# A change to a kernel

A Trainium2 kernel in raw Bass. Each change is traced through the code before it is run; then its result is given, and at the end why.

## The inputs

From the reference program:

~~~python
D_MODEL = 1024
BATCH = 1
SEQ = 512
DEPTH = 1
CHUNK = 64
N_HEADS = 8
HEAD_DIM = 64
D_ATTN = N_HEADS * HEAD_DIM
LEFT_CHUNKS = 8
BAND = (LEFT_CHUNKS + 1) * CHUNK
REL_CLIP = 128
N_REL = 2 * REL_CLIP + 1
D_CONV = D_MODEL // 2
CONV_W = 31
N_BRANCH = 2
D_IN = 2 * D_CONV + 3 * D_ATTN + N_BRANCH * D_MODEL
PEER_HEADS = 8
PEER_NKEYS = 128
PEER_N = PEER_NKEYS * PEER_NKEYS
PEER_DQ = 256
PEER_DH = PEER_DQ // 2
PEER_TOPK = 16
PEER_BLOCK = 128
EPS = 1e-6
NEG_INF = -1e30
kernel_name = 'hybrid_conv_chunkattn_peer_adaln'
_drawn_inputs = setup_inputs
def setup_inputs(seed: int = 0) -> dict:
    key = jax.random.key(seed)
    ks = jax.random.split(key, 24)
    f32 = jnp.float32
    def nrm(k, shape, scale):
        return jax.random.normal(k, shape, f32) * scale
    L, D = DEPTH, D_MODEL
    return {
        'x': nrm(ks[0], (BATCH, SEQ, D), 1.0),
        'c': nrm(ks[1], (BATCH, D), 1.0),
        'w_ada': nrm(ks[2], (L, D, 6 * D), 0.5 * D ** -0.5),
        'b_ada': nrm(ks[3], (L, 6 * D), 0.02),
        'norm1_g': 1.0 + nrm(ks[4], (L, D), 0.1),
        'norm2_g': 1.0 + nrm(ks[5], (L, D), 0.1),
        'w_in': nrm(ks[6], (L, D, D_IN), D ** -0.5),
        'conv_dw': nrm(ks[7], (L, CONV_W, D_CONV), CONV_W ** -0.5),
        'conv_b': nrm(ks[8], (L, D_CONV), 0.02),
        'conv_ln_g': 1.0 + nrm(ks[9], (L, D_CONV), 0.1),
        'conv_ln_b': nrm(ks[10], (L, D_CONV), 0.02),
        'w_conv_out': nrm(ks[11], (L, D_CONV, D), D_CONV ** -0.5),
        'q_norm_g': 1.0 + nrm(ks[12], (L, HEAD_DIM), 0.1),
        'k_norm_g': 1.0 + nrm(ks[13], (L, HEAD_DIM), 0.1),
        'rel_bias': nrm(ks[14], (L, N_HEADS, N_REL), 0.5),
        'w_attn_out': nrm(ks[15], (L, D_ATTN, D), D_ATTN ** -0.5),
        'w_out': nrm(ks[16], (L, D, D), D ** -0.5),
        'peer_wq': nrm(ks[17], (L, D, PEER_HEADS * PEER_DQ), D ** -0.5),
        'peer_keys': nrm(ks[18], (L, PEER_HEADS, 2, PEER_NKEYS, PEER_DH), PEER_DH ** -0.5),
        'peer_u': nrm(ks[19], (L, PEER_N, D), D ** -0.5),
        'peer_v': nrm(ks[20], (L, PEER_N, D), PEER_HEADS ** -0.5),
    }
def setup_inputs(seed=0):
    import zlib
    import numpy as np
    out = dict(_drawn_inputs(seed))
    spreads = {}
    factors = {'b_ada': 4.096,
     'norm1_g': 4.14,
     'norm2_g': 2.697,
     'conv_b': 8.0,
     'conv_ln_g': 4.216,
     'conv_ln_b': 23.077,
     'q_norm_g': 8.0,
     'k_norm_g': 8.0,
     'rel_bias': 4.995}
    for name, (base, spread) in spreads.items():
        noise = np.random.default_rng([zlib.crc32(name.encode()), seed]).standard_normal(out[name].shape)
        drawn = base * np.exp(spread * noise) if base else spread * noise
        out[name] = __import__('jax').numpy.asarray(drawn.astype(out[name].dtype))
    for name, factor in factors.items():
        out[name] = (out[name] * factor).astype(out[name].dtype)
    return out
~~~

## The kernel

This version passes the check below. Parts that the changes do not touch are left out, as marked.

~~~python
from contextlib import ExitStack
import numpy as np
import concourse.bass as bass
from concourse import mybir
ACT = mybir.ActivationFunctionType
ALU = mybir.AluOpType
AX = mybir.AxisListType
F32 = mybir.dt.float32
F32R = mybir.dt.float32r
U32 = mybir.dt.uint32
P = 128
T = 512
D = 1024
DC = D // P
TT = T // P
EPS = 1e-6
HEADS = 8
HD = 64
CHUNK = 64
TAPS = 31
CC = 4
PH = 8
TOPK = 16
NKEY = 128
LOWEST = -3.0e38
MASKED = -1e30
RING = 4
COL = {}
_at = 0
for _name, _n in (("b_ada", 6 * DC), ("g1", DC), ("g2", DC), ("dw", CC * TAPS), ("conv_b", CC),
                  ("ln_g", CC), ("ln_b", CC), ("qg", 1), ("kg", 1)):
    COL[_name] = (_at, _n)
    _at += _n
PAR_COLS = _at
GLU0, QK0, V0, MIX0 = 0, 8, 16, 20
MIX = []
for _m in range(DC):
    MIX += [("gate", _m, 0), ("gate", _m, 1)]
    if _m == 1:
        MIX += [("out", 0), ("out", 1)]
    if _m > 1:
        MIX += [("out", _m)]
WOUT0 = MIX0 + len(MIX)
WQ0 = WOUT0 + DC
FRONT = WQ0 + 2 * PH
SLABS = NKEY
VBASE = FRONT + SLABS
UNITS = VBASE + SLABS
TB = 32
SC = 5
LAG = 3
ND = T - P
DT = ND // P
GT = DT
PICKS = PH * TOPK
TOPK_UNITS = 20
MAP_UNITS = 4 * TT
G_FIRST = 40
G_UNITS = 8
G_TURNS = ND // (2 * TB)
G_LAST = G_FIRST + G_TURNS * G_UNITS
POOL_FIRST, POOL_LAST = WQ0 + 2, FRONT + G_FIRST + 2
assert TOPK_UNITS + MAP_UNITS < G_FIRST and G_LAST < SLABS
G_DOTS = 12
DOTS_A = G_TURNS * G_DOTS
LATE_TURNS = (SLABS - G_LAST) // 8 - 1
assert DOTS_A + LATE_TURNS * 12 + 8 == PICKS
ACT_HOTS = (1, 3, 4, 6, 7)
C_RING = 8
C_LEAD = 3
ADA = 6 * DC
ADA_FIRST = 2 * DC
def block_program(nc, w_front, w_ada, c_d, par_d, const_d, selt_d, x_d, toep_d, keys_d, u_d, v_d, u_rows_d, g_d, a_d, x2_d, out_d):
    ctx = ExitStack()
    with ctx:
        def sb(name, shape, dt=F32):
            return ctx.enter_context(nc.sbuf_tensor("sb_" + name, shape, dt))
        def sem(name):
            return ctx.enter_context(nc.semaphore(name))
        w_hi = sb("w_hi", [P, RING, 1024], F32R)
        w_lo = sb("w_lo", [P, RING, 1024], F32R)
        act_hi = sb("act_hi", [P, DC, T], F32R)
        act_lo = sb("act_lo", [P, DC, T], F32R)
        mix_hi = sb("mix_hi", [P, DC, T], F32R)
        mix_lo = sb("mix_lo", [P, DC, T], F32R)
        stage = sb("stage", [P, RING, 1024])
        x = sb("x", [P, DC, T])
        wide = sb("wide", [P, DC, T])
        par = sb("par", [P, PAR_COLS])
        const = sb("const", [P, 6 * P])
        htok = sb("htok", [P, D])
        selt = htok[0:16, :]
        mod = sb("mod", [P, ADA])
        small = sb("small", [P, 160])
        scr = sb("scr", [P, 13952])
        ident = const[:, 0:P]
        ones = const[:, P:2 * P]
        iota = const[:, 2 * P:3 * P]
        sel = const[:, 3 * P:4 * P].rearrange("p (m c) -> p m c", c=16)
        niota = const[:, 5 * P:6 * P]
        iota16 = const[:, 4 * P:4 * P + 16]
        def col(name, i=0, n=1):
            return par[:, COL[name][0] + i:COL[name][0] + i + n]
        def at(off, shape):
            n = int(np.prod(shape))
            v = scr[:, off:off + n]
            if len(shape) == 2:
                return v.rearrange("p (a b) -> p a b", b=shape[1])
            if len(shape) == 3:
                return v.rearrange("p (a b c) -> p a b c", b=shape[1], c=shape[2])
            return v
        vtok = at(0, [TT, 512])
        y = at(2048, [CC, T])
        U_W = TAPS - 1 + T
# ... lines 115 to 130 left out
        IJW = 3
        wf = wide[:, :, :].rearrange("p a b -> p (a b)")
        def wat(off, n):
            return wf[:, off:off + n]
# ... lines 135 to 163 left out
        bank = [ctx.enter_context(nc.psum_tensor(f"bank{b}", [P, 512], F32)) for b in range(8)]
        SB = bank[0:4]
        STAT, XB = bank[1], (bank[2], bank[3])
        UB = bank[4:8]
# ... lines 168 to 181 left out
        w_round = sem("w_round")
        w_split = sem("w_split")
# ... lines 184 to 225 left out
        ijt_ok = sem("ijt_ok")
        ijt_cp = sem("ijt_cp")
        hot_ok = sem("hot_ok")
        g_ok = sem("g_ok")
# ... lines 230 to 234 left out
        ht_ok = sem("ht_ok")
        ht_cp = sem("ht_cp")
        x2_out = sem("x2_out")
        x2_in = sem("x2_in")
        idx_ok = sem("idx_ok")
        col_ok = sem("col_ok")
        row_in = [sem(f"row_in{i}") for i in range(4)]
        dot_ok = sem("dot_ok")
        d4_ok = sem("d4_ok")
        g3_ok = sem("g3_ok")
# ... lines 245 to 249 left out
        def sums_read(n):
            if n < QK0:
                return (sig_ok if n % 2 == 0 else u_ok), n // 2 + 1
            if n < V0:
                return sq_ok, DC + n - QK0 + 1
            if n < MIX0:
                return v_ok, n - V0 + 1
            if n < WOUT0:
                kind = MIX[n - MIX0]
                return (m_ok, kind[1] + 1) if kind[0] == "out" else (sig_ok, CC + 2 * kind[1] + kind[2] + 1)
            return (x2_ok, n - WOUT0 + 1) if n < WQ0 else (qf_ok, n - WQ0 + 1)
        block = ctx.enter_context(nc.Block())
        @block.sync
        def _(sp):
            sp.dma_start(x[:, :, :], x_d.rearrange("c p t -> p c t")).then_inc(x_in, 16)
            def load(n, slot, src):
                if not isinstance(n, int) or n >= RING:
                    sp.wait_ge(w_split, n - RING + 1)
                return sp.dma_start(stage[:, slot, :], src.rearrange("a p n -> p (a n)"))
            def load_ada(n, k):
                if not isinstance(n, int) or n >= 4:
                    sp.wait_ge(ada_used, n - 3)
                src = w_ada[n:n + 1] if isinstance(n, int) else w_ada[bass.ds(n, 1)]
                sp.dma_start(ada[:, k, :], src.rearrange("a p n -> p (a n)")).then_inc(ada_in[k], 16)
            for n in range(4):
                load_ada(n, n)
            with sp.Fori(1, 3) as turn:
                for k in range(4):
                    load_ada(turn * 4 + k, k)
            for n in range(RING):
                slot = n
                load(n, slot, w_front[n:n + 1]).then_inc(w_in[slot], 16)
            for n in range(12, ADA_FIRST):
                load_ada(n, n % 4)
            with sp.Fori(1, FRONT // RING) as turn:
                for slot in range(RING):
                    load(turn * RING + slot, slot, w_front[bass.ds(turn * RING + slot, 1)]).then_inc(w_in[slot], 16)
            with sp.Fori(0, SLABS // RING) as turn:
                for slot in range(RING):
                    load(turn * RING + (FRONT + slot), slot, u_d[bass.ds(turn * RING + slot, 1)]).then_inc(w_in[slot], 16)
            def slab_load(k, s, first=False):
                if not first:
                    sp.wait_ge(c_mul, k * 4 - 4)
                for i in range(2):
                    sp.wait_ge(a_out[i], k * 32 + 32)
                sp.dma_start(gtile[:, s, :, :, :].rearrange("p b j t -> p b (j t)"),
                             g_d[:, :, bass.ds(k * 4 * TB, 4 * TB)].rearrange("b p n -> p b n")
                             ).then_inc(gt_in[s], 16)
                sp.dma_start(atile[:, s, :, :], a_d[bass.ds(k * 4, 4)].rearrange("a p t -> p a t")
                             ).then_inc(at_in[s], 16)
            for s in range(2):
                sp.wait_ge(gw_out[s], 16 * G_TURNS)
            slab_load(0, 0, True)
            def v_loads(half, s):
                for slot in range(RING):
                    load(half * RING + (VBASE + slot), slot, v_d[bass.ds(half * RING + slot, 1)]).then_inc(w_in[slot], 16)
                if s is not None:
                    slab_load(half + 1, s)
            v_loads(0, None)
            slab_load(1, 1, True)
            with sp.Fori(0, SLABS // RING // 2 - 1) as tt2:
                v_loads(tt2 * 2 + 1, 0)
                v_loads(tt2 * 2 + 2, 1)
            v_loads(SLABS // RING - 1, None)
            sp.dma_start(wide[:, :, :], x2_d.rearrange("c p t -> p c t")).then_inc(x2_in, 16)
            for m in range(DC):
                sp.wait_ge(fin_ok, m + 1)
                sp.dma_start(out_d[m], fin[:, m % 2, :]).then_inc(out_in[m % 2], 16)
            for i in range(2):
                sp.wait_ge(out_in[i], 16 * DC // 2)
        @block.gpsimd
        def _(pool):
            nc.gpsimd.memset(u[:, :, 0:TAPS - 1], 0.0).then_inc(msk_ok, 1)
            for h in range(HEADS):
                if h >= 2:
                    pool.wait_ge(sb_ok, TT * (h - 1))
                pool.dma_start(toep[:, h % 2, :], toep_d[:, h, :]).then_inc(toep_in[h % 2], 16)
                pool.wait_ge(toep_in[h % 2], 16 * (h // 2 + 1))
                nc.gpsimd.memset(toep[0:CHUNK, h % 2, T - CHUNK:T], MASKED).then_inc(msk_ok, 1)
            pool.wait_ge(o_ok, HEADS)
            for n in range(ADA_FIRST, ADA):
                if n >= ADA_FIRST + 2:
                    pool.wait_ge(ada_used, n - 1)
                pool.dma_start(ada2[:, n % 2, :], w_ada[n]).then_inc(ada2_in[n % 2], 16)
            pool.wait_ge(m_ok, DC)
            pool.dma_start(keys[:, :, :], keys_d).then_inc(keys_in, 16)
            def split_unit(n, slot):
                pool.wait_ge(w_round, n + 1)
                if isinstance(n, int):
                    pool.wait_ge(w_split, n)
                else:
                    pool.nop(nofuse=True)
                nc.gpsimd.tensor_tensor(w_lo[:, slot, :], stage[:, slot, :], w_hi[:, slot, :].bitcast(F32),
                                        ALU.subtract).then_inc(w_split, 1)
            for n in range(POOL_FIRST, WQ0 + 4):
                split_unit(n, n % RING)
            pool.wait_ge(a_pre, 2 * DC)
            pool.dma_start(x2_d.rearrange("c p t -> p c t"), x[:, :, :]).then_inc(x2_out, 16)
            with pool.Fori(WQ0 // RING + 1, POOL_LAST // RING - 1) as turn:
                for slot in range(RING):
                    split_unit(turn * RING + slot, slot)
            pool.wait_ge(x2_out, 16)
            pool.wait_ge(idx_ok, 1)
            def gather(which, k, b, table):
                nc.gpsimd.tensor_copy(idxc[:, b:b + 1], idx3[:, which, bass.ds(k, 1)]).then_inc(col_ok, 1)
                pool.wait_ge(col_ok, k + (which * PICKS + 1))
                pool.nop(nofuse=True)
                pool.indirect_dma_start(rows[:, b, :], None, table,
                                        bass.IndirectOffsetOnAxis(ap=idxc[:, b:b + 1], axis=0)
                                        ).then_inc(row_in[b], 16)
            for b in range(4):
                gather(0, b, b, u_rows_d)
            for n in range(POOL_LAST // RING * RING - RING, POOL_LAST):
                split_unit(n, n % RING)
            with pool.Fori(1, PICKS // 4) as t:
                for b in range(4):
                    pool.wait_ge(dot_ok, t * 4 + (b - 3))
                    gather(0, t * 4 + b, b, u_rows_d)
            v_rows_d = v_d.rearrange("j i d -> (j i) d")
            for b in range(4):
                pool.wait_ge(dot_ok, PICKS - 3 + b)
                gather(1, b, b, v_rows_d)
            def late_gathers(t):
                for b in range(4):
                    pool.wait_ge(acc_ok, t * 4 + (b - 2))
                    gather(1, t * 4 + b, b, v_rows_d)
            with pool.Fori(1, PICKS // 4) as t:
                late_gathers(t)
        def round_unit(act, n, slot):
            act.wait_ge(w_in[slot], 16 * (n // RING + 1) if isinstance(n, int) else n[1])
            nn = n if isinstance(n, int) else n[0]
            if not isinstance(n, int) or n >= RING:
                act.wait_ge(w_used, nn - RING + 1)
            nc.scalar.activation(w_hi[:, slot, :], stage[:, slot, :], ACT.Copy).then_inc(w_round, 1)
        @block.scalar
        def _(act):
            act.dma_start(par[:, :], par_d).then_inc(par_in, 16)
            act.dma_start(const[:, :], const_d).then_inc(par_in, 16)
            act.dma_start(selt, selt_d).then_inc(selt_in, 16)
            act.dma_start(cond, c_d.to_broadcast([P, D])).then_inc(cond_in, 16)
            act.wait_ge(cond_in, 16)
            nc.scalar.activation(cond, cond, ACT.Silu).then_inc(cond_ok, 1)
            act.wait_ge(x_in, 16)
            squares = 0
            def square(src, used):
                nonlocal squares
                if used > 0:
                    act.wait_ge(sq_used, used)
                nc.scalar.activation(sq[:, squares % 2, :], src, ACT.Square).then_inc(sq_ok, 1)
                squares += 1
            for m in range(DC):
                square(x[:, m, :], squares - 1)
            act.wait_ge(ms_ok, 1)
            nc.scalar.activation(rstd, rstd, ACT.Sqrt).then_inc(rt_ok, 1)
            for n in range(3):
                round_unit(act, n, n % RING)
            hi = 0
            def act_round(m, done):
                nonlocal hi
                act.wait_ge(a_pre, done + m + 1)
                nc.scalar.activation(act_hi[:, m, :], tmp[:, m % 2, :], ACT.Copy).then_inc(a_hi, 1)
                hi += 1
            for m in range(DC):
                act_round(m, 0)
            def evac(n):
                pb = UB[n % 4][:, :]
                act.wait_ge(w_used, n + 1)
                if n < QK0:
                    if n % 2 == 0:
                        i = n // 2
                        if i >= 2:
                            act.wait_ge(u_ok, i - 1)
                        nc.scalar.activation(tmp[:, i % 2, :], pb, ACT.Sigmoid).then_inc(sig_ok, 1)
                elif n < V0:
                    nc.scalar.activation(wide[:, n - QK0, :], pb, ACT.Copy).then_inc(qk_ok, 1)
                    square(pb, squares - 1)
# ... lines 426 to 473 left out
            def mix_evac(n):
                kind = MIX[n - MIX0]
                if kind[0] == "gate":
                    _, m, br = kind
                    act.wait_ge(w_used, n + 1)
                    if m >= 2:
                        act.wait_ge(m_ok, m - 1)
                    nc.scalar.activation(gate[:, 2 * (m % 2) + br, :], UB[n % 4][:, :], ACT.Sigmoid).then_inc(sig_ok, 1)
# ... lines 482 to 499 left out
            def merged_round(m):
                nonlocal hi
                if m == 0:
                    act.wait_ge(w_used, WOUT0 - 1)
                act.wait_ge(m_ok, m + 1)
                nc.scalar.activation(act_hi[:, m, :], wide[:, m, :], ACT.Copy).then_inc(a_hi, 1)
                hi += 1
            for m in range(DC):
                merged_round(m)
            for n in range(WOUT0, WQ0):
                m = n - WOUT0 - 1
                if m >= 0:
# ... lines 512 to 518 left out
            for m in range(DC):
                act_round(m, DC)
                if m % 4 == 3:
                    act.wait_ge(ht_ok, m + 1)
                    nc.scalar.activation(htok[:, (m - 3) * P:(m + 1) * P], XB[m // 4][:, :], ACT.Copy).then_inc(ht_cp, 1)
            def wq_evac(c):
                n = WQ0 + c
                act.wait_ge(w_used, n + 1)
                if c >= 2:
                    act.wait_ge(ks_ok, c - 1)
                nc.scalar.activation(qf[:, c % 2, :], UB[n % 4][:, :], ACT.Copy).then_inc(qf_ok, 1)
            def ks_evac(c):
                act.wait_ge(ks_ok, c + 1)
                nc.scalar.activation(scores[:, :, c, :], XB[c % 2][:, :].rearrange("p (t k) -> p t k", t=TT),
                                     ACT.Copy).then_inc(sc_ok, 1)
            for c in range(2 * PH):
                if c >= 1:
                    wq_evac(c - 1)
                round_unit(act, WQ0 + c + 3, (WQ0 + c + 3) % RING)
                if c >= 2:
                    ks_evac(c - 2)
# ... lines 540 to 542 left out
            def slab(t, per, b, first=False):
                q = t * per + b
                if not first:
                    k = (b - 1) % 4
                    act.wait_ge(w_used, q + FRONT)
                    if not isinstance(q, int) or q >= 3:
                        act.wait_ge(a_out[k % 2], (t * (per // 2) + (b - 1) // 2) * 16)
                    nc.scalar.activation(ga[:, k % 2, :], UB[k][:, 0:ND], ACT.Gelu).then_inc(ge_ok, 1)
                turns = t * (per // 4) + (FRONT // RING + 1 + (b + 3) // 4)
                round_unit(act, (q + (FRONT + 3), turns * 16), (b + 3) % RING)
                if not first:
                    act.wait_ge(ge_ok, q)
# ... lines 555 to 558 left out
            for q in range(TOPK_UNITS, G_FIRST):
# ... lines 560 to 565 left out
                tt, at_unit = divmod(q - TOPK_UNITS - 9, 4)
                if at_unit == 0 and 0 <= tt < DT:
                    act.wait_ge(ijt_ok, tt + 1)
                    for c in range(3):
                        nc.scalar.activation(ijt[:, c, tt * P:(tt + 1) * P], XB[tt % 2][:, c * P:(c + 1) * P],
                                             ACT.Copy, scale=-1.0 if c == 1 else 1.0).then_inc(ijt_cp, 1)
            def g_turn(it, first):
                n_hot = len(ACT_HOTS)
                for b in range(G_UNITS):
                    for c0 in range(0, n_hot, 2):
                        some = range(c0, min(c0 + 2, n_hot))
                        for c in some:
                            if not (first and b == 0):
                                act.wait_ge(g_ok, it * (2 * TB // 4) + (2 * b + ACT_HOTS[c] // 4 - 1))
                            jcol = ijt[:, 1, bass.ds(it * (2 * TB) + (8 * b + ACT_HOTS[c]), 1)]
                            if not (first and b == 0 and c < 2):
                                act.wait_ge(hotw_ok, it * (n_hot * G_UNITS) + (b * n_hot + c - 1))
                            nc.scalar.activation(zsq[:, (b * n_hot + c) % 2, :], iota, ACT.Square, bias=jcol
                                                 ).then_inc(z_ok, 1)
                        for c in some:
                            wcol = ijt[:, 2, bass.ds(it * (2 * TB) + (8 * b + ACT_HOTS[c]), 1)]
                            act.wait_ge(z_ok, it * (n_hot * G_UNITS) + (b * n_hot + c + 1))
                            nc.scalar.activation(hot[:, ACT_HOTS[c], 1, :], zsq[:, (b * n_hot + c) % 2, :], ACT.Relu,
                                                 scale=-4.0, bias=wcol).then_inc(hotw_ok, 1)
                    slab(it, G_UNITS, G_FIRST + b)
                    for j in (2 * b, 2 * b + 1):
                        s, o = divmod(4 * j, TB)
                        if o == 0 and not first:
                            act.wait_ge(gw_out[s], it * 16)
                        act.wait_ge(g_ok, it * (2 * TB // 4) + (j + 1))
                        nc.scalar.activation(gb[:, s, :, o:o + 4].rearrange("p j t -> p t j"),
                                             bank[j % 4][:, :].rearrange("p (t j) -> p t j", t=4),
                                             ACT.Copy).then_inc(g_cp, 1)
                        if o == TB - 4:
                            act.wait_ge(g_cp, it * (2 * TB // 4) + (j + 1))
                            act.dma_start(g_d[bass.ds(it * 2 + s, 1)].rearrange("a p n -> p (a n)"),
                                          gb[:, s, :, :].rearrange("p j t -> p (j t)")).then_inc(gw_out[s], 16)
            g_turn(0, True)
            with act.Fori(1, G_TURNS) as it:
                g_turn(it, False)
            with act.Fori(G_LAST // 4, SLABS // 4 - 1) as turn:
                for b in range(4):
                    slab(turn, 4, b)
            def coefficients(r, b):
                act.wait_ge(c_mul, r + 1)
                act.wait_ge(w_used, r + (VBASE - C_RING + 1))
                nc.scalar.activation(mix_hi[:, b % C_RING, 0:ND], cf[:, b % 2, :], ACT.Copy).then_inc(c_hi, 1)
            for b in range(4):
                slab(SLABS // 4 - 1, 4, b)
                if b:
                    coefficients(b - 1, b - 1)
                if b == 2:
                    act.wait_ge(d4_ok, PICKS // 4)
                    nc.scalar.activation(g3, dots, ACT.Gelu).then_inc(g3_ok, 1)
            def v_turn(t, last):
                for b in range(C_RING):
                    r = t * C_RING + b
                    if isinstance(t, int) and r == 0:
                        slab_end()
                    if not (last and b + 3 >= C_RING):
                        turns = t * 2 + (VBASE // RING + 1 + (b + 3) // 4)
                        round_unit(act, (r + (VBASE + 3), turns * 16), (b + 3) % RING)
                    if not (last and b + C_LEAD >= C_RING):
                        coefficients(r + C_LEAD, b + C_LEAD)
            def slab_end():
                act.wait_ge(w_used, VBASE)
                act.wait_ge(a_out[1], 16 * (SLABS // 2 - 1))
                nc.scalar.activation(ga[:, 1, :], UB[3][:, 0:ND], ACT.Gelu).then_inc(ge_ok, 1)
                act.wait_ge(ge_ok, SLABS)
                act.dma_start(a_d[SLABS - 1], ga[:, 1, :]).then_inc(a_out[1], 16)
            v_turn(0, False)
            with act.Fori(1, SLABS // C_RING - 1) as t:
# ... lines 638 to 640 left out
        def _(dve):
            count = {"step": 0}
            def link(ins):
                count["step"] += 1
                ins.then_inc(step, 1)
                dve.wait_ge(step, count["step"])
            def mark(ins):
                count["step"] += 1
                ins.then_inc(step, 1)
                return count["step"]
            def split_unit(n, slot):
                dve.wait_ge(w_round, n + 1)
                nc.vector.tensor_tensor(w_lo[:, slot, :], stage[:, slot, :], w_hi[:, slot, :].bitcast(F32),
                                        ALU.subtract).then_inc(w_split, 1)
            lo = 0
            def lo_part(dst, src, hi_ap):
                nonlocal lo
                dve.wait_ge(a_hi, lo + 1)
                nc.vector.tensor_tensor(dst, src, hi_ap.bitcast(F32), ALU.subtract).then_inc(a_lo, 1)
                lo += 1
            def ada_unit(n, src, by, arrived, value):
                dve.wait_ge(arrived, value)
                nc.vector.tensor_tensor_reduce(src, src, by, 1.0, 0.0, ALU.mult, ALU.add,
                                               mod[:, n:n + 1]).then_inc(ada_used, 1)
            def ada_rest(n):
                if n == ADA_FIRST:
                    dve.wait_ge(cond_ok, 2)
                ada_unit(n, ada2[:, n % 2, :], cond2, ada2_in[n % 2], 16 * ((n - ADA_FIRST) // 2 + 1))
            dve.wait_ge(par_in, 32)
            link(nc.vector.tensor_scalar(small[:, 40:41], col("qg"), HD ** -0.5, None, ALU.mult))
            def norm_scale(width):
                count["ms"] = count.get("ms", 0) + 1
                nc.vector.tensor_scalar(rstd, STAT[:, :], 1.0 / width, EPS, ALU.mult, ALU.add).then_inc(ms_ok, 1)
                dve.wait_ge(rt_ok, count["ms"])
                link(nc.vector.reciprocal(rstd, rstd))
            def modulated(a0, b0, w_first):
                for m in range(DC + 1):
# ... lines 678 to 687 left out
                    if m in (3, 5) and w_first is not None:
                        split_unit(w_first + (m - 3) // 2, (w_first + (m - 3) // 2) % RING)
            dve.wait_ge(cond_ok, 1)
            for n in range(ADA_FIRST - 4):
# ... lines 692 to 717 left out
            for n in range(MIX0):
                if n <= V0:
                    split_unit(n + 2, (n + 2) % RING)
                if n == V0:
                    split_unit(n + 3, (n + 3) % RING)
                j = n - 1
                if 0 <= j < QK0 and j % 2 == 1:
# ... lines 725 to 746 left out
            for n in range(MIX0, MIX0 + 3):
                split_unit(n, n % RING)
            def o_lo(pair):
                nonlocal lo
                dve.wait_ge(a_hi, lo + 1)
                nc.vector.tensor_tensor(mix_lo[:, CC + pair, :], UB[2 + pair % 2][:, :],
                                        mix_hi[:, CC + pair, :].bitcast(F32), ALU.subtract).then_inc(a_lo, 1)
                lo += 1
# ... lines 755 to 777 left out
            def merge(m):
                n = MIX0 + MIX.index(("out", m))
                dve.wait_ge(w_used, n + 1)
                dve.wait_ge(sig_ok, CC + 2 * m + 2)
                a = mark(nc.vector.tensor_tensor(gate[:, 2 * (m % 2), :], gate[:, 2 * (m % 2), :], UB[n % 4][:, :], ALU.mult))
                b = mark(nc.vector.tensor_tensor(gate[:, 2 * (m % 2) + 1, :], gate[:, 2 * (m % 2) + 1, :], XB[m % 2][:, :],
                                                 ALU.mult))
                dve.wait_ge(step, b)
                nc.vector.tensor_tensor(wide[:, m, :], gate[:, 2 * (m % 2), :], gate[:, 2 * (m % 2) + 1, :],
                                        ALU.add).then_inc(m_ok, 1)
# ... lines 788 to 792 left out
            for i in range(CC):
                nc.vector.tensor_tensor(y[:, i, :], y[:, i, :], rstd, ALU.subtract).then_inc(y_ok, 1)
            split_unit(MIX0 + 3, (MIX0 + 3) % RING)
            dve.wait_ge(sq_used, 2 * DC + CC)
            norm_scale(512)
            split_unit(MIX0 + 4, (MIX0 + 4) % RING)
            for i in range(CC):
                nc.vector.tensor_tensor(y[:, i, :], y[:, i, :], rstd, ALU.mult).then_inc(y_nrm, 1)
# ... lines 801 to 804 left out
            for n in range(MIX0 + 3, WOUT0):
                split_unit(n + 2, (n + 2) % RING)
                ada_rest(ADA_FIRST + n - MIX0)
                if MIX[n - 1 - MIX0][0] == "out":
# ... lines 809 to 818 left out
            link(nc.vector.tensor_tensor(small[:, 16:24], small[:, 16:24], col("g2", 0, DC), ALU.mult))
            for n in range(WOUT0, WQ0 + 1):
                if n < WQ0:
                    split_unit(n + 2, (n + 2) % RING)
                    ada_rest(ADA_FIRST + n - MIX0)
                m = n - 1 - WOUT0
# ... lines 825 to 834 left out
            def topk(tt, h):
# ... lines 836 to 838 left out
                last = {}
                for part in range(5):
                    for p in range(2):
                        s = scores[:, tt, 2 * h + p, :]
                        v, ix = sv[:, tt, 2 * h + p, :], si[:, tt, 2 * h + p, :]
                        if part:
                            dve.wait_ge(step, last[p])
                        if part == 0:
                            ins = nc.vector.max(v[:, 0:8], s)
                        elif part == 1:
                            ins = nc.vector.max_index(ix[:, 0:8], v[:, 0:8], s)
                        elif part == 2:
                            ins = nc.vector.match_replace(mr[:, p, :], v[:, 0:8], s, LOWEST)
                        elif part == 3:
                            ins = nc.vector.max(v[:, 8:16], mr[:, p, :])
                        else:
# ... lines 855 to 869 left out
                nc.vector.tensor_tensor(top[:, tt, :, :], top[:, tt, :, :],
                                        small[:, 80 + PH * tt:80 + PH * tt + PH].rearrange(
                                            "p (h o) -> p h o", o=1).to_broadcast([P, PH, TOPK]), ALU.subtract
                                        ).then_inc(tk_ok, 1)
            eq = hot16.rearrange("p (c r) -> p c r", r=TOPK)
            eq4 = hot16.rearrange("p (h k r) -> p h k r", h=PH, k=TOPK)
            def indices(at_, tt, part):
                pv = pos[:, tt, :, :].rearrange("p h k -> p (h k)")
                if part == 0:
                    mark(nc.vector.tensor_scalar(ranku[:, 0, :], pv, 4, None, ALU.logical_shift_right))
                    mark(nc.vector.tensor_scalar(ranku[:, 1, :], pv, 15, None, ALU.bitwise_and))
                    link(nc.vector.tensor_copy(sif, si[:, tt, :, :].rearrange("p c k -> p (c k)")))
                    link(nc.vector.tensor_copy(rank[:, :, :], ranku[:, :, :]))
                    if at_ >= 2:
                        dve.wait_ge(ijt_ok, at_ - 1)
                if part < 2:
                    link(nc.vector.tensor_tensor(eq, rank[:, part, :].rearrange("p (c o) -> p c o", o=1).to_broadcast(
                        [P, P, TOPK]), iota16.rearrange("p (o r) -> p o r", o=1).to_broadcast([P, P, TOPK]),
                        ALU.is_equal))
                if part < 2:
                    six = sif.rearrange("p (h two r) -> p h two r", h=PH, two=2)[:, :, part:part + 1, :]
                    link(nc.vector.tensor_tensor(eq4, eq4, six.to_broadcast([P, PH, TOPK, TOPK]), ALU.mult))
                    link(nc.vector.tensor_reduce(ijw[:, part, :], eq, AX.X, ALU.add))
                if part == 2:
                    dve.wait_ge(te_ok, TT)
                    e = top[:, tt, :, :]
                    link(nc.vector.tensor_reduce(small[:, 64:72], e, AX.X, ALU.add))
                    link(nc.vector.reciprocal(small[:, 72:80], small[:, 64:72]))
                    nc.vector.tensor_tensor(ijw[:, 2, :].rearrange("p (h k) -> p h k", h=PH), e,
                                            small[:, 72:80].rearrange("p (h o) -> p h o", o=1).to_broadcast(
                                                [P, PH, TOPK]), ALU.mult).then_inc(ijw_ok, 1)
                    dve.wait_ge(ijw_ok, at_ + 1)
                    if tt == GT:
                        mark(nc.vector.scalar_tensor_tensor(out=idx3[:, 0, :], in0=ijw[:, 0, :], scalar=float(NKEY),
                                                            in1=ijw[:, 1, :], op0=ALU.mult, op1=ALU.add))
                        mark(nc.vector.scalar_tensor_tensor(out=idx3[:, 1, :], in0=ijw[:, 1, :], scalar=float(NKEY),
                                                            in1=ijw[:, 0, :], op0=ALU.mult, op1=ALU.add))
                        link(nc.vector.tensor_copy(w3, ijw[:, 2, :]))
                        nc.vector.memset(small[:, 61:62], 0.0).then_inc(idx_ok, 1)
            for at_ in range(TT):
                for part in range(3):
                    indices(at_, (GT + at_) % TT, part)
            dve.wait_ge(ijt_cp, 3 * DT)
            dve.wait_ge(ht_cp, 2)
            def dot(k4, b):
                dve.wait_ge(row_in[b], (k4 + 1) * 16)
                nc.vector.tensor_tensor_reduce(rows[:, b, :], rows[:, b, :], htok[:, :], 1.0, 0.0, ALU.mult, ALU.add,
                                               dot4[:, b:b + 1]).then_inc(dot_ok, 1)
                if b == 3:
                    dve.wait_ge(dot_ok, k4 * 4 + 4)
                    nc.vector.tensor_copy(dots[:, bass.ds(k4 * 4, 4)], dot4).then_inc(d4_ok, 1)
                    dve.wait_ge(d4_ok, k4 + 1)
            dve.wait_ge(w_split, POOL_LAST)
            def g_turn(it, first):
                for b in range(G_UNITS):
                    split_unit(it * G_UNITS + (FRONT + G_FIRST + b + 2), (b + 2) % RING)
                    for t in range(8 * b, 8 * b + 8):
                        if t % 4 == 0 and not (first and t < 8):
                            dve.wait_ge(g_ok, it * (2 * TB // 4) + (t // 4 - 1))
                        icol, jcol, wcol = (ijt[:, c, bass.ds(it * (2 * TB) + t, 1)] for c in range(3))
                        nc.vector.tensor_scalar(hot[:, t % 8, 0, :], iota, icol, None, ALU.is_equal).then_inc(hot_ok, 1)
                        if t % 8 not in ACT_HOTS:
                            nc.vector.tensor_scalar(hot[:, t % 8, 1, :], niota, jcol, wcol, ALU.is_equal, ALU.mult
                                                    ).then_inc(hot_ok, 1)
                        if t % 16 in (3, 7, 11):
                            d = t // 16 * 3 + t % 16 // 4
                            dot(it * (G_DOTS // 4) + d // 4, d % 4)
            g_turn(0, True)
            with dve.Fori(1, G_TURNS) as it:
                g_turn(it, False)
            with dve.Fori(0, LATE_TURNS) as turn:
                for b in range(8):
                    split_unit(turn * 8 + (FRONT + G_LAST + b + 2), (b + 2) % RING)
                    for d in range(b * 3 // 2, (b + 1) * 3 // 2):
                        dot(turn * 3 + (DOTS_A // 4 + d // 4), d % 4)
            def multiply(r, t, b):
                s = b // 4 % 2
                if b % 4 == 0:
                    dve.wait_ge(gt_in[s], (t + (b // 8 + 1)) * 16)
                    dve.wait_ge(at_in[s], (t + (b // 8 + 1)) * 16)
                if not isinstance(r, int) or r >= 2:
                    dve.wait_ge(c_lo, r - 1)
                nc.vector.tensor_tensor(cf[:, b % 2, :].rearrange("p (b t) -> p b t", t=TB),
                                        atile[:, s, b % 4, :].rearrange("p (b t) -> p b t", t=TB),
                                        gtile[:, s, :, b % 4, :], ALU.mult).then_inc(c_mul, 1)
            def coef_lo(r, b):
                dve.wait_ge(c_hi, r + 1)
                nc.vector.tensor_tensor(mix_lo[:, b % C_RING, 0:ND], cf[:, b % 2, :],
                                        mix_hi[:, b % C_RING, 0:ND].bitcast(F32), ALU.subtract).then_inc(c_lo, 1)
            for b in range(4):
                split_unit(VBASE - 8 + b + 2, (b + 2) % RING)
                for d in (2 * b, 2 * b + 1):
                    dot(PICKS // 4 - 2 + d // 4, d % 4)
            for b in range(4):
                if b:
                    multiply(b - 1, 0, b - 1)
                split_unit(VBASE - 4 + b + 2, (b + 2) % RING)
                if b:
                    coef_lo(b - 1, b - 1)
            nc.vector.memset(acc, 0.0).then_inc(acc_ok, 1)
            dve.wait_ge(g3_ok, 1)
            link(nc.vector.tensor_tensor(w3, w3, g3, ALU.mult))
            def v_turn(t, last):
                for b in range(C_RING):
                    r = t * C_RING + b
                    more = not (last and b + C_LEAD >= C_RING)
                    if more:
                        multiply(r + C_LEAD, t, b + C_LEAD)
                    if not (last and b + 2 >= C_RING):
                        split_unit(r + (VBASE + 2), (b + 2) % RING)
                    if more:
                        coef_lo(r + C_LEAD, b + C_LEAD)
                    dve.wait_ge(row_in[b % 4], (t * 2 + (PICKS // 4 + b // 4 + 1)) * 16)
                    dve.wait_ge(acc_ok, r + 1)
                    nc.vector.scalar_tensor_tensor(out=acc, in0=rows[:, b % 4, :], scalar=w3[:, bass.ds(r, 1)],
                                                   in1=acc, op0=ALU.mult, op1=ALU.add).then_inc(acc_ok, 1)
            v_turn(0, False)
            with dve.Fori(1, SLABS // C_RING - 1) as t:
                v_turn(t, False)
            v_turn(SLABS // C_RING - 1, True)
            dve.wait_ge(x2_in, 16)
            for m in range(DC):
                dve.wait_ge(t3_ok, m + 1)
                if m >= 2:
                    dve.wait_ge(out_in[m % 2], 16 * (m // 2))
                nc.vector.scalar_tensor_tensor(out=fin[:, m % 2, :], in0=bank[m][:, :],
                                               scalar=mod[:, 5 * DC + m:5 * DC + m + 1], in1=wide[:, m, :],
                                               op0=ALU.mult, op1=ALU.add).then_inc(fin_ok, 1)
        @block.tensor
        def _(pe):
            sums = 0
            def sum_squares(m, n, lhs=None, out=None):
                nonlocal sums
                pe.wait_ge(sq_ok, sums + 1)
                nc.tensor.matmul(STAT[:, :] if out is None else out, ones if lhs is None else lhs,
                                 sq[:, sums % 2, :], start=(m == 0), stop=(m == n - 1)).then_inc(sq_used, 1)
                sums += 1
            def product(out, slot, dcs, rhs_hi, rhs_lo, col0=0):
                for i, dc in enumerate(dcs):
                    w = slice(col0 + dc * P, col0 + (dc + 1) * P)
                    nc.tensor.matmul(out, w_hi[:, slot, w], rhs_hi[:, dc, :], start=(i == 0), stop=False)
                    nc.tensor.matmul(out, w_hi[:, slot, w], rhs_lo[:, dc, :], start=False, stop=False)
                    last = nc.tensor.matmul(out, w_lo[:, slot, w], rhs_hi[:, dc, :], start=False,
                                            stop=(i == len(dcs) - 1))
                return last
# ... lines 1015 to 1119 left out
            merged_lo = DC + 2 * CC
            for n in range(WOUT0, WQ0):
                unit(n, act_hi, act_lo, merged_lo if n == WOUT0 else None)
                if n > WOUT0:
# ... lines 1124 to 1126 left out
            def key_scores(c):
                pe.wait_ge(qf_ok, c + 1)
                if c == 0:
                    pe.wait_ge(ht_cp, 2)
                if c >= 2:
                    pe.wait_ge(sc_ok, c - 1)
                for tt in range(TT):
                    last = nc.tensor.matmul(XB[c % 2][:, tt * P:(tt + 1) * P], qf[:, c % 2, tt * P:(tt + 1) * P],
                                            keys[:, c, :], start=True, stop=True)
                last.then_inc(ks_ok, 1)
            for m in range(DC):
                pe.wait_ge(a_pre, DC + m + 1)
                nc.tensor.transpose(XB[m // 4][:, m % 4 * P:(m % 4 + 1) * P], tmp[:, m % 2, GT * P:(GT + 1) * P], ident
                                    ).then_inc(ht_ok, 1)
            for c in range(2 * PH):
                n = WQ0 + c
                unit(n, act_hi, act_lo, h2_lo if c == 0 else None)
                if c == 0:
# ... lines 1145 to 1149 left out
            def slab(t, per, b):
                q = t * per + b
                pe.wait_ge(w_split, q + (FRONT + 1))
                if isinstance(q, int) and q < 4:
                    pe.wait_ge(*sums_read(FRONT - 4 + q))
                else:
                    pe.wait_ge(ge_ok, q - 3)
                product(UB[b % 4][:, 0:ND], b % RING, range(DC), act_hi[:, :, 0:ND], act_lo[:, :, 0:ND]
                        ).then_inc(w_used, 1)
            for q in range(4):
                slab(0, 4, q)
            with pe.Fori(1, (TOPK_UNITS + 4) // 4) as turn:
                for b in range(4):
                    slab(turn, 4, b)
            for q in range(TOPK_UNITS + 4, G_FIRST):
                slab(0, 4, q)
                tt, at_unit = divmod(q - TOPK_UNITS - 8, 4)
                if at_unit == 0 and 0 <= tt < DT:
                    pe.wait_ge(ijw_ok, tt + 2)
                    if tt >= 2:
                        pe.wait_ge(ijt_cp, 3 * (tt - 1))
                    for c in range(3):
                        last = nc.tensor.transpose(XB[tt % 2][:, c * P:(c + 1) * P], ijw[:, c, :], ident)
                    last.then_inc(ijt_ok, 1)
            pe.wait_ge(ijt_cp, 3 * DT)
            def g_turn(it, first):
                for b in range(G_UNITS):
                    slab(it, G_UNITS, G_FIRST + b)
                    for t in range(8 * b, 8 * b + 8):
                        j = t // 4
                        if t % 4 == 0 and not (first and j < 4):
                            pe.wait_ge(g_cp, it * (2 * TB // 4) + (j - 3))
                        on_act = sum(x % 8 in ACT_HOTS for x in range(t + 1))
                        if t % 8 in ACT_HOTS:
                            pe.wait_ge(hotw_ok, it * (len(ACT_HOTS) * G_UNITS) + on_act)
                        pe.wait_ge(hot_ok, it * ((16 - len(ACT_HOTS)) * G_UNITS) + (2 * (t + 1) - on_act))
                        last = nc.tensor.matmul(bank[j % 4][:, (t % 4) * P:(t % 4 + 1) * P], hot[:, t % 8, 0, :],
                                                hot[:, t % 8, 1, :], start=True, stop=True)
                        if t % 4 == 3:
                            last.then_inc(g_ok, 1)
            g_turn(0, True)
            with pe.Fori(1, G_TURNS) as it:
                g_turn(it, False)
            with pe.Fori(G_LAST // 4, SLABS // 4) as turn:
                for b in range(4):
                    slab(turn, 4, b)
            pe.wait_ge(g_cp, ND // 4)
            def v_slab(r, b, first=False, final=False):
                pe.wait_ge(w_split, r + (VBASE + 1))
                pe.wait_ge(c_lo, r + 1)
                for m in range(DC):
                    if first and m >= 4:
                        pe.wait_ge(ge_ok, SLABS - 7 + m)
                    w = slice(m * P, (m + 1) * P)
                    slot, c = b % RING, b % C_RING
                    nc.tensor.matmul(bank[m][:, 0:ND], w_hi[:, slot, w], mix_hi[:, c, 0:ND], start=first, stop=False)
                    nc.tensor.matmul(bank[m][:, 0:ND], w_hi[:, slot, w], mix_lo[:, c, 0:ND], start=False, stop=False)
                    last = nc.tensor.matmul(bank[m][:, 0:ND], w_lo[:, slot, w], mix_hi[:, c, 0:ND], start=False, stop=final)
                last.then_inc(w_used, 1)
            for b in range(C_RING):
                v_slab(b, b, first=(b == 0))
            with pe.Fori(1, SLABS // C_RING - 1) as t:
                for b in range(C_RING):
                    v_slab(t * C_RING + b, b)
            for b in range(C_RING):
                v_slab(SLABS - C_RING + b, b, final=(b == C_RING - 1))
            pe.wait_ge(acc_ok, PICKS + 1)
            for m in range(DC):
                nc.tensor.transpose(bank[m][:, ND:T], acc[:, m * P:(m + 1) * P], ident).then_inc(t3_ok, 1)
def layouts(i):
    f = lambda a: np.ascontiguousarray(np.asarray(a))
    def units(w):
        k, n = w.shape
        return w.reshape(k // P, P, n // P, P).transpose(2, 1, 0, 3).reshape(n // P, P, k)
    def cols(v):
        return np.asarray(v).reshape(-1, P).T
# ... lines 1226 to 1236 left out
    par = np.concatenate([cols(w["b_ada"][0]), cols(w["norm1_g"][0]), cols(w["norm2_g"][0]), dw,
                          cols(w["conv_b"][0]), cols(w["conv_ln_g"][0]), cols(w["conv_ln_b"][0]),
                          np.tile(w["q_norm_g"][0], 2)[:, None], np.tile(w["k_norm_g"][0], 2)[:, None]], axis=1)
# ... lines 1240 to 1262 left out
def kernel(**inputs):
# ... lines 1264 to 1267 left out
    aps = [nc.dram_tensor(f"{k}_dram", a.shape, F32, kind="ExternalInput").ap() for k, a in arrays.items()]
    g_d = nc.dram_tensor("g_scratch", (ND // TB, P, NKEY * TB), F32, kind="Internal").ap()
    a_d = nc.dram_tensor("a_scratch", (SLABS, P, ND), F32, kind="Internal").ap()
    x2_d = nc.dram_tensor("x2_scratch", (DC, P, T), F32, kind="Internal").ap()
    out_d = nc.dram_tensor("out_dram", (DC, P, T), F32, kind="ExternalOutput").ap()
# ... lines 1273 to 1276 left out
~~~

## The check

Each version is built for the chip and then run in the instruction-level simulator with its race detector on. The run must end, and the outputs must be finite and agree with the reference within bounds. A version can fail by a data race, a semaphore race, a deadlock, NaN or inf, wrong values, a read of memory that it has not written, or a refusal by the build. The simulator fills memory that was never written with NaN and refuses most reads of bytes that still belong to an earlier tile.

## Change 1, to the kernel above

~~~diff
--- before.py
+++ after.py
@@ -61,10 +61,12 @@
 G_LAST = G_FIRST + G_TURNS * G_UNITS
 POOL_FIRST, POOL_LAST = WQ0 + 2, FRONT + G_FIRST + 2
 assert TOPK_UNITS + MAP_UNITS < G_FIRST and G_LAST < SLABS
+EARLY_DOTS = 20
+EARLY_SLAB = 24
+EARLY_TURNS = 4
 G_DOTS = 12
-DOTS_A = G_TURNS * G_DOTS
-LATE_TURNS = (SLABS - G_LAST) // 8 - 1
-assert DOTS_A + LATE_TURNS * 12 + 8 == PICKS
+DOTS_A = EARLY_DOTS + G_TURNS * G_DOTS
+assert DOTS_A <= PICKS <= DOTS_A + SLABS - 4 - G_LAST
 ACT_HOTS = (1, 3, 4, 6, 7)
 C_RING = 8
 C_LEAD = 3
@@ -345,7 +347,7 @@
                 split_unit(n, n % RING)
             pool.wait_ge(a_pre, 2 * DC)
             pool.dma_start(x2_d.rearrange("c p t -> p c t"), x[:, :, :]).then_inc(x2_out, 16)
-            with pool.Fori(WQ0 // RING + 1, POOL_LAST // RING - 1) as turn:
+            with pool.Fori(WQ0 // RING + 1, (FRONT + EARLY_SLAB) // RING) as turn:
                 for slot in range(RING):
                     split_unit(turn * RING + slot, slot)
             pool.wait_ge(x2_out, 16)
@@ -359,12 +361,18 @@
                                         ).then_inc(row_in[b], 16)
             for b in range(4):
                 gather(0, b, b, u_rows_d)
-            for n in range(POOL_LAST // RING * RING - RING, POOL_LAST):
+            def u_gather(t, b):
+                pool.wait_ge(dot_ok, t * 4 + (b - 3))
+                gather(0, t * 4 + b, b, u_rows_d)
+            with pool.Fori(1, EARLY_TURNS) as t:
+                for b in range(4):
+                    split_unit(t * 4 + (FRONT + EARLY_SLAB - 4 + b), b)
+                    u_gather(t, b)
+            for n in range(FRONT + EARLY_SLAB + 4 * EARLY_TURNS - 4, POOL_LAST):
                 split_unit(n, n % RING)
-            with pool.Fori(1, PICKS // 4) as t:
+            with pool.Fori(EARLY_TURNS, PICKS // 4) as t:
                 for b in range(4):
-                    pool.wait_ge(dot_ok, t * 4 + (b - 3))
-                    gather(0, t * 4 + b, b, u_rows_d)
+                    u_gather(t, b)
             v_rows_d = v_d.rearrange("j i d -> (j i) d")
             for b in range(4):
                 pool.wait_ge(dot_ok, PICKS - 3 + b)
@@ -906,11 +914,6 @@
                                                             in1=ijw[:, 0, :], op0=ALU.mult, op1=ALU.add))
                         link(nc.vector.tensor_copy(w3, ijw[:, 2, :]))
                         nc.vector.memset(small[:, 61:62], 0.0).then_inc(idx_ok, 1)
-            for at_ in range(TT):
-                for part in range(3):
-                    indices(at_, (GT + at_) % TT, part)
-            dve.wait_ge(ijt_cp, 3 * DT)
-            dve.wait_ge(ht_cp, 2)
             def dot(k4, b):
                 dve.wait_ge(row_in[b], (k4 + 1) * 16)
                 nc.vector.tensor_tensor_reduce(rows[:, b, :], rows[:, b, :], htok[:, :], 1.0, 0.0, ALU.mult, ALU.add,
@@ -919,6 +922,15 @@
                     dve.wait_ge(dot_ok, k4 * 4 + 4)
                     nc.vector.tensor_copy(dots[:, bass.ds(k4 * 4, 4)], dot4).then_inc(d4_ok, 1)
                     dve.wait_ge(d4_ok, k4 + 1)
+            for at_ in range(TT):
+                for part in range(3):
+                    indices(at_, (GT + at_) % TT, part)
+                if at_ == 1:
+                    dve.wait_ge(ht_cp, 2)
+                for k4 in {1: (0, 1), 2: (2,), 3: (3, 4)}.get(at_, ()):
+                    for b in range(4):
+                        dot(k4, b)
+            dve.wait_ge(ijt_cp, 3 * DT)
             dve.wait_ge(w_split, POOL_LAST)
             def g_turn(it, first):
                 for b in range(G_UNITS):
@@ -933,15 +945,16 @@
                                                     ).then_inc(hot_ok, 1)
                         if t % 16 in (3, 7, 11):
                             d = t // 16 * 3 + t % 16 // 4
-                            dot(it * (G_DOTS // 4) + d // 4, d % 4)
+                            dot(it * (G_DOTS // 4) + (EARLY_DOTS // 4 + d // 4), d % 4)
             g_turn(0, True)
             with dve.Fori(1, G_TURNS) as it:
                 g_turn(it, False)
-            with dve.Fori(0, LATE_TURNS) as turn:
-                for b in range(8):
-                    split_unit(turn * 8 + (FRONT + G_LAST + b + 2), (b + 2) % RING)
-                    for d in range(b * 3 // 2, (b + 1) * 3 // 2):
-                        dot(turn * 3 + (DOTS_A // 4 + d // 4), d % 4)
+            with dve.Fori(0, (PICKS - DOTS_A) // 4) as turn:
+                for b in range(4):
+                    split_unit(turn * 4 + (FRONT + G_LAST + b + 2), (b + 2) % RING)
+                    dot(turn + DOTS_A // 4, b)
+            for q in range(G_LAST + PICKS - DOTS_A, SLABS - 4):
+                split_unit(FRONT + q + 2, (q + 2) % RING)
             def multiply(r, t, b):
                 s = b // 4 % 2
                 if b % 4 == 0:
~~~

### Trace

1. Hunks in order.
- Constants: adds `EARLY_DOTS = 20`, `EARLY_SLAB = 24`, `EARLY_TURNS = 4`; `DOTS_A` changes, `LATE_TURNS` goes, and there is a new assert.
- Pool split loop: the end moves to `(FRONT + EARLY_SLAB) // RING` (`w_lo`, `w_split`).
- Pool gathers: new `u_gather`; a loop of splits mixed with gathers, a new start of the unrolled splits, and the u loop starts at `EARLY_TURNS` (`rows`, `idxc`, `row_in`, `col_ok`, `dot_ok`).
- DVE: the `indices` loop moves below `dot`, and 20 dots are placed inside it (`dot4`, `dots`, `d4_ok`, `htok`).
- DVE `g_turn`: the dot index is shifted by `EARLY_DOTS // 4`.
- DVE late loop: 4 units and 4 dots per turn, then a residual split loop.

2. Constants. `MIX` has 2+4+18 = 24 entries, so WOUT0=44, WQ0=52, FRONT=68, VBASE=196. ND=384, G_TURNS=6, G_LAST=88, POOL_LAST=110, PICKS=128. New DOTS_A = 20+72 = 92. The assert reads 92 <= 128 <= 92+128-4-88 = 128, true with equality. The only uses of `LATE_TURNS` in the printed code were the old assert and the loop, and both are replaced.

3. Pool split coverage. Units 54, 55 come first. The Fori over 14..22 gives units 56..91. The new loop t=1..3 calls `split_unit(t * 4 + (FRONT + EARLY_SLAB - 4 + b), b)`: t=1 gives 92..95, t=3 gives 100..103, and 92%4=0 matches slot b=0. The unrolled range starts at 68+24+16-4 = 104 and runs to 109. Each unit is split once by Pool, and `w_split` reaches 110. Gathers: 0..3, then 4..15, then 16..127. Coverage closes.

4. Does the mixing deadlock? DVE `indices` at at_=2 waits `ijt_ok` 1, which PE gives at q=28 after `w_split` 97, that is unit 96. Pool reaches unit 96 at t=2, b=0, after gather 7, which needs `dot_ok` 4. Dots 0..7 are issued after at_=1, so this is met. At_=3 waits `ijt_ok` 2, from PE q=32, needing unit 100. Pool splits 100 after gather 11, which needs `dot_ok` 8; that is met. Gathers 12..15 need `dot_ok` 9..12, met by k4=2 after at_=2. Units 104..109 need no further dots: unit 109 is rounded in ACT slab 38, which needs `w_used` 106 from PE q=37. PE q=36 needs `ijw_ok` 4, given by at_=3 before its dots. Gathers 16..19 then need `dot_ok` 13..16, met by k4=3. The chain is acyclic.

5. Does `idx_ok` still arrive with Pool stopped at unit 91? `indices` part 2 waits `te_ok` TT, which comes from the ACT exponentials. With `w_split` at 92, PE completes q=23, so ACT can pass slab 24. The exponentials and their placement (lines 560 to 565) are left out. Nothing printed contradicts a placement at q=20..23, so this stays open and carries no finding.

6. Early dots. `dot(k4, b)` waits `row_in[b]` at (k4+1)*16. `htok` is covered by the moved `dve.wait_ge(ht_cp, 2)` ahead of the first dot. `dot4` is reused only after `dve.wait_ge(d4_ok, k4 + 1)`. Pool rewrites `rows[b]` only after the matching `dot_ok`. Where `dots` and `dot4` live is left out; no printed line shows a clash. The operands are the same kinds in SBUF as in the existing dots.

7. `g_turn` dots. it=0 begins at k4 = 5 (dot 20), and it=5 ends at k4 = 15+5+2 = 22 (dot 91). `g_turn` splits are 68+40+2 = 110 up to 157. No gap or overlap.

8. Late loop. `dve.Fori(0, (PICKS - DOTS_A) // 4)` is 9 turns. Turn 0: units 158..161, slots 2,3,0,1 (158%4=2), dots 92..95. Turn 8: units 190..193, dots k4 = 8+23 = 31, that is 124..127. All 128 dots are done here, and `w_split` becomes 194. The residual `range(G_LAST + PICKS - DOTS_A, SLABS - 4)` is range(124,124), empty.

9. What comes after it on DVE? The diff's last hunk ends inside `multiply`. Below `coef_lo` these lines stay:
`for b in range(4):` / `split_unit(VBASE - 8 + b + 2, (b + 2) % RING)` / `for d in (2 * b, 2 * b + 1):` / `dot(PICKS // 4 - 2 + d // 4, d % 4)`.
The unit is 196-8+2 = 190 at b=0 and 193 at b=3; the dots are k4=30 and 31, picks 120..127. In the old code the late loop was 4 turns of 8, units 158..189 and dots 72..119, so this block supplied the last four units and eight dots. Now it repeats both.

10. Does a wait protect the repeated split of unit 190? It waits only `w_round >= 191`, long since met, then reads `stage[:, 2, :]` and `w_hi[:, 2, :]` and writes `w_lo[:, 2, :]`. SP's load of unit 194 into stage slot 2 waits `w_split >= 191`, which the first split of 190 released. That DMA write and the repeated DVE read of `stage` slot 2 are unordered. PE reads `w_lo` slot 2 for slab 122 after `w_split >= 191`, and the repeated DVE write waits on no `w_used` for unit 190. That is a second unordered pair. The Trainium skill's architecture page says that engines run in parallel and synchronize only through semaphores, so nothing else orders them.

11. The repeated dots. Pool's `pool.wait_ge(dot_ok, PICKS - 3 + b)` needs 125..128, all met at the end of the ninth turn. So `gather(1, b, b, v_rows_d)` writes `rows[:, b, :]` while the repeated dots read and rewrite the same rows; their `row_in` waits (31*16, 32*16) are already met. In `dot` with b == 3, `dve.wait_ge(dot_ok, k4 * 4 + 4)` is also stale, so the copy can read `dot4` before the last reduction lands. The Trainium skill's VectorE page warns that a same-engine read-after-write without a semaphore is not safe. `dots` 120..127 may hold products with v rows.

12. Counts later. `w_split` is 198 after the repeat while real splits reach 193. SP and PE waits for units 194..197 are then satisfied before those splits run, so PE may multiply by unfinished `w_lo`. Over-counting makes waits pass early; it creates no blocking cycle.

13. Weighing. The Pool handover and the early interleaving close, apart from the unseen exponentials and buffer placement. The remaining tail block duplicates four splits and eight dots. Its first instructions touch `stage`, `w_lo` and `rows` with no ordering against SP, PE and the Pool gathers, on every schedule. Wrong values would follow, but the race detector should meet the unordered accesses first. The forecast is a data race.

Verdict before the run: it fails with a data race (chance of passing: 4 in 100).

### Result

The version failed with a data race.

~~~text
RaceCondition: Single-core race (core 0)
READ(sb_stage) without proper synchronization with prior op WRITE(sb_stage) that updates w_in2 to 784, but this READ only waited on w_in2 >= 768. The prior op is SDMA packets on HWDGE queue of SP (qSPDynamicHW) engines 0,1,2,3,4,5,6,7,8,9,10,11,12,13,14,15 (#211 on engine 0).
Prior Instruction I-193 :  SP DMACopy out=[dt.float32@sb_stage_set+2048:[[4096, 128], [1, 1024]], R64[SP_bcreg0_lo:SP_bcreg0_hi]] in=[dt.float32@u_dram_set:R[SP_tmp_191][[1024, 128], [1, 1024]], R64[SP_bcreg0_lo:SP_bcreg0_hi]] queue=qSPDynamicHW mode=Copy oob_is_err=True cce_op=AluOpType.bypass single_packet=False ant_dge_precooked=True  update:S[w_in2]+=16
Current Instruction I-6826 : DVE TensorTensor wait:S[w_round]>=191 out=[dt.float32r@sb_w_lo_set+2048:[[4096, 128], [1, 1024]]] in=[dt.float32@sb_stage_set+2048:[[4096, 128], [1, 1024]], dt.float32@sb_w_hi_set+2048:[[4096, 128], [1, 1024]]] op=AluOpType.subtract  update:S[w_split]++1
~~~

## Trying a fix

Steps 9 and 10 found this. The DVE read in I-6826 is the repeated split of unit 190: `w_round` >= 191 proves `w_in2` >= 768 only, while SP's I-193 loads unit 194 into `stage` slot 2, bringing `w_in2` to 784. The duplicate tail block must go.

~~~diff
--- before.py
+++ after.py
@@ -971,8 +971,4 @@
                                         mix_hi[:, b % C_RING, 0:ND].bitcast(F32), ALU.subtract).then_inc(c_lo, 1)
             for b in range(4):
-                split_unit(VBASE - 8 + b + 2, (b + 2) % RING)
-                for d in (2 * b, 2 * b + 1):
-                    dot(PICKS // 4 - 2 + d // 4, d % 4)
-            for b in range(4):
                 if b:
                     multiply(b - 1, 0, b - 1)
~~~

The nine late turns already split units 158 to 193 and finish dots 92 to 127. The next printed block continues at 194, so `w_split`, `dot_ok` and `d4_ok` again reach 194, 128 and 32 when due. ACT's wait for `d4_ok` 32 comes after unit 193 is rounded, so no cycle forms. The remaining risk is an overlap of `dots` or `dot4` with buffers live in `indices`, whose placement is left out; that could show as wrong values. Chance of passing: 89 in 100.

The patched version passed the check.

The pass confirms that nine late turns alone cover units 158 to 193 and dots 92 to 127. It also bears out the early dots' placement, which the forecast left open, for this schedule in the simulator; the patched version was not run on a chip. The patch cures the fault by removing repeated work. It adds no wait and gives up no overlap or part of the change. No other printed block repeats a unit.

## Why change 1 failed

The rule comes from the code's ring protocol: one split and one `w_split` increment per unit, since the increment gives the slot away. In the kernel before the change the tail block held the first and only split of 190..193, and each later load into those slots waited for it.

A chip would be harmed too. The skill's architecture page orders engines only through semaphores, so `w_lo` can mix unit 194's stage with unit 190's `w_hi`. Early waits and double dots can add wrong values.

The trace in hindsight. The forecast before the first run was right. Steps 8 to 10 decided it, and they hold: nine turns reach unit 193, the kept block starts again at 190, and step 10 names the very pair that the run reported. The further faults in steps 10 to 12 (`w_lo` against PE, `rows` against the v gathers, the stale `dot4` wait, `w_split` at 198) follow from the same block and go with it. Steps 5 and 6 left the placement of the exponentials, `dots` and `dot4` open. The patched version keeps `EARLY_SLAB = 24` and all 20 early dots and passed, so neither brought a fault that the check sees.

To carry over. When a loop's trip count is rewritten to cover a whole range, list the units of every block that follows it on the same engine. A kept tail block that repeats a unit uses a ring slot already given away and over-counts the semaphore that guards it.
